# A change to a kernel

A Trainium2 kernel in raw Bass. Each change is traced through the code before it is run; then its result is given, and at the end why.

## The inputs

From the reference program:

~~~python
D_MODEL = 1024
BATCH = 1
SEQ = 256
DEPTH = 1
MEM_LEN = 256
SSM_WIDTH = 512
SSM_GROUP = 16
SSM_GROUPS = SSM_WIDTH // SSM_GROUP
SSM_STATE = 64
DSA_HEADS = 8
DSA_HEAD_DIM = 64
IDX_HEADS = 4
IDX_DIM = 64
IDX_TOPK_MAX = 256
Q_BLOCK = 128
MEM_HEADS = 4
MEM_HEAD_DIM = 128
N_BRANCHES = 3
ROPE_THETA = 10000.0
N_GROUPS = 4
EXPERTS_PER_GROUP = 8
N_EXPERTS = N_GROUPS * EXPERTS_PER_GROUP
TOP_K_EXPERTS = 2
EXPERT_FF = 512
EPS = 1e-6
IN_SPLITS = (SSM_WIDTH, DSA_HEADS * DSA_HEAD_DIM, DSA_HEAD_DIM, DSA_HEAD_DIM, IDX_HEADS * IDX_DIM, IDX_DIM, IDX_HEADS, MEM_HEADS * MEM_HEAD_DIM, N_BRANCHES * D_MODEL)
IN_COLS = sum(IN_SPLITS)
F32 = jnp.float32
DEPTH_2 = 2
SWA_HEADS = 8
SWA_KV_HEADS = 2
SWA_HEAD_DIM = 64
SWA_WINDOW = 128
SWA_BLOCK = 128
GLA_HEADS = 4
GLA_DK = D_MODEL // 2 // GLA_HEADS
GLA_DV = D_MODEL // GLA_HEADS
GLA_GATE_RANK = 16
GLA_TAU = 16.0
GLA_CHUNK = 64
D_FF = 2816
SWA_Q_W = SWA_HEADS * SWA_HEAD_DIM
SWA_KV_W = SWA_KV_HEADS * SWA_HEAD_DIM
def setup_inputs(seed=0):
    out = dict(first_inputs(seed))
    for name, value in second_inputs(seed + 1).items():
        if name != "x":
            out[name + "_2"] = value
    return out
def setup_inputs(seed=0):
    import zlib
    import numpy as np
    out = dict(_drawn_inputs(seed))
    spreads = {}
    factors = {'g_mem': 2.828,
     'lam_re': 8.0,
     'g_q': 3.005,
     'g_k': 4.494,
     'g_qm': 4.674,
     'g_km': 3.171,
     'b_group': 3.103,
     'b_expert': 3.42,
     'ffn1_norm_2': 4.233,
     'mix_norm_2': 3.057,
     'swa_q_norm_2': 8.0,
     'swa_k_norm_2': 8.0,
     'swa_sinks_2': 4.661,
     'gla_gate_bias_2': 2.988,
     'gla_out_norm_2': 6.419,
     'ffn2_norm_2': 5.13}
    for name, (base, spread) in spreads.items():
        noise = np.random.default_rng([zlib.crc32(name.encode()), seed]).standard_normal(out[name].shape)
        drawn = base * np.exp(spread * noise) if base else spread * noise
        out[name] = __import__('jax').numpy.asarray(drawn.astype(out[name].dtype))
    for name, factor in factors.items():
        out[name] = (out[name] * factor).astype(out[name].dtype)
    return out
~~~

## The kernel

This version passes the check below. Parts that the changes do not touch are left out, as marked.

~~~python
from contextlib import ExitStack
import numpy as np
import concourse.bass as bass
from concourse import mybir
F32 = mybir.dt.float32
F32R = mybir.dt.float32r
BF16 = mybir.dt.bfloat16
I32 = mybir.dt.int32
ALU = mybir.AluOpType
ACT = mybir.ActivationFunctionType
AX = mybir.AxisListType.X
P = 128
D = 1024
KB = D // P
SEQ = 256
NT = SEQ // P
# ... lines 17 to 23 left out
EXPERTS = 32
# ... lines 25 to 27 left out
EXTRA_TILES = (2 * SEQ) // (SLOTS + 1)
# ... lines 29 to 39 left out
GLA_CHUNK = 64
TOPK = SEQ // 4
# ... lines 42 to 47 stand in the diff
SCAN_PIECES = [(n, kh, t) for n in SCAN_PANELS for kh in range(2) for t in range(2)]
# ... lines 49 to 55 stand in the diff
VECTOR_STEPS_LAYER = 70
SCALAR_STEPS_LAYER = 40
VECTOR_STEPS_MOE = 14
class Order:
    def __init__(self):
        self.n, self.at, self.open, self.per = 0, {}, [], {}
    def event(self, name, by=1):
        assert name not in self.at, name
        self.at[name] = (self.n, tuple(x for x, _ in self.open))
# ... lines 65 to 71 left out
    def number(self, name, regs):
        n, loops = self.at[name]
        for x in loops:
            n = regs[x] * self.per[x] + n
        return n
# ... lines 77 to 93 left out
def plan():
    units, shape, tiles, split = Order(), {}, Order(), Order()
    marks = {s: Order() for s in SIGNALS}
    banks, fills, bank_of = [Order() for _ in range(8)], [], {}
    def unit(name, nk, w):
        units.event(name)
        shape[name] = (nk, w)
    def fill(name, b):
        banks[b].event(name)
        bank_of[name] = b
# ... lines 104 to 116 left out
    def mark(signal, *events):
        for e in events:
            marks[signal].event(e)
    def turn(tag, into, rows=False, gained=True, stats=True, split=True):
        parts = [(tag, hh, t) for hh in range(2) for t in range(2)]
        if rows:
            mark("rows", *parts)
        if gained and split:
            mark("gained", *parts)
        if split:
            mark("turned_hi", *parts)
        mark("turned", *parts)
        if stats:
            mark("rstd", tag)
        for b, (_, hh, t) in zip(into, parts):
            fill((tag + "T", hh, t), b)
    def panel(name, w=512, halves=2):
        for kh in range(halves):
# ... lines 135 to 140 left out
    turn("mem", (3, 0, 1, 2), split=False)
    mark("ssm_act", 0, 1); mark("ssm_vec", 0, 1); mark("ssm_params", "b")
    mark("ssm_weights", 0, 1)
    mark("trig", 0, 1, 2, 3)
    mark("angle", 0, 1, 2, 3)
# ... lines 146 to 151 stand in the diff
    mark("evacuated", ("glu", 0), ("glu", 1))
    mark("heads", "dq", "dk", "mq", "mk")
# ... lines 154 to 194 left out
    mark("heads_turned", ("mqT", 0), ("mkT", 0), ("mqT", 1), ("mkT", 1))
# ... lines 196 to 198 left out
    mark("gates", "ssm", "dsa", "mem")
    for i, br in enumerate(("ssm", "dsa", "mem")):
        for c in range(2):
# ... lines 202 to 208 stand in the diff
            fill(("wo", c, t), 4 + 2 * c + t)
    mark("residual", *(("wo", c, t) for c in range(2) for t in range(2)))
    mark("gained", *(("f", hh, t) for hh in range(2) for t in range(2)))
    mark("rstd", "f")
    for b, (hh, t) in enumerate((hh, t) for hh in range(2) for t in range(2)):
# ... lines 214 to 220 left out
        for kh in range(2 if w == 512 else 1):
# ... lines 222 to 389 left out
def bass_hybrid_moe_then_swa_gla(nc, A, out):
    units, unit_shape, banks, bank_of, marks, tiles, split = plan()
    unit_names = list(units.at)
    PRE_UNITS = unit_names.index((("wo", 1), 1)) + 1
    with ExitStack() as ctx:
        def sbuf(name, shape, dt=F32):
            return ctx.enter_context(nc.sbuf_tensor(name, shape, dt))
        def semaphore(name):
            return ctx.enter_context(nc.semaphore(name))
        def placed(name, shape, dt=F32):
            return -(-nc.sbuf_base // 32) * 32, sbuf(name, shape, dt)
        def view_at(name, shape, offset, dt):
            return nc.alloc_sbuf_tensor_at(name, shape, dt, offset=offset)
        at_raw, raw = placed("raw", [P, RAW, UNIT])
        at_hi, w_hi = placed("w_hi", [P, SPLIT, UNIT], F32R)
        at_lo, w_lo = placed("w_lo", [P, SPLIT, UNIT], F32R)
        raw_r = view_at("raw_r", [P, RAW, UNIT], at_raw, F32R)
        lo_f = view_at("lo_f", [P, SPLIT, UNIT], at_lo, F32)
        at_a, a_hi = placed("a_hi", [P, KB, SEQ], F32R)
# ... lines 409 to 419 stand in the diff
        C = sbuf("C", [P, C_SIZE])
        W_SIZE = 19304
# ... lines 422 to 453 left out
        def area(off, *shape):
            n = int(np.prod(shape))
            assert off + n <= W_SIZE, (off, shape)
            v = W[:, off:off + n]
            if len(shape) == 2:
                return v.rearrange("p (a b) -> p a b", b=shape[1])
            if len(shape) == 3:
                return v.rearrange("p (a b c) -> p a b c", b=shape[1], c=shape[2])
            if len(shape) == 4:
                return v.rearrange("p (a b c d) -> p a b c d", b=shape[1], c=shape[2], d=shape[3])
            return v
# ... lines 465 to 494 left out
        sc_a = xn[:, 0, 0:512].rearrange("p (a b) -> p a b", b=SEQ)
# ... lines 496 to 503 stand in the diff
        relu = area(o_P, 4, 2, SEQ)
# ... lines 505 to 513 left out
        W_r = view_at("W_r", [P, 8192 + 2 * UNIT], at_W + 4 * R_OFF, F32R)
# ... lines 515 to 518 left out
        pre_raw = ([(raw[:, i, :], raw_r[:, i, :]) for i in range(RAW)]
                   + [(lo_f[:, i, :], w_lo[:, i, :]) for i in range(SPLIT)])
# ... lines 521 to 527 stand in the diff
        spread = y_flat[1][:, 512:512 + SEQ]
        h_rows = [b[:, :, :].rearrange("p k s -> p (k s)").rearrange("p (t d) -> p t d", t=2) for b in (a_hi, a_lo)]
        low_g, low_u, sil_e, hid_e = (xn[:, i // 2, 512 * (i % 2):512 * (i % 2) + 512] for i in range(4))
        o = 1664
        before = area(o, P); o += P
# ... lines 533 to 547 left out
        extra = area(o, EXPERTS); o += 32
# ... lines 549 to 591 left out
        done = {s: semaphore(s) for s in SIGNALS}
        bank_filled = [semaphore(f"bank_filled{b}") for b in range(8)]
        bank_freed = [semaphore(f"bank_freed{b}") for b in range(8)]
        weights_loaded = [semaphore(f"weights_loaded{i}") for i in range(RAW)]
# ... lines 596 to 601 stand in the diff
        expert_lo = semaphore("expert_lo")
        expert_used = semaphore("expert_used")
        tables_loaded = semaphore("tables_loaded")
        x_loaded = semaphore("x_loaded")
        mem_loaded = semaphore("mem_loaded")
        const_loaded = semaphore("const_loaded")
        rows_loaded = semaphore("rows_loaded")
        par_loaded = semaphore("par_loaded")
        b_loaded = semaphore("b_loaded")
        c_loaded = semaphore("c_loaded")
        pos_loaded = semaphore("pos_loaded")
        zeroed = semaphore("zeroed")
        block2_loaded = semaphore("block2_loaded")
        wgl_loaded = semaphore("wgl_loaded")
        stored = semaphore("stored")
        vector_step = semaphore("vector_step")
        scalar_step = semaphore("scalar_step")
        pool_step = semaphore("pool_step")
        pe_step = semaphore("pe_step")
        class Engine:
# ... lines 622 to 624 left out
            def nth(self, signal, event):
                return marks[signal].number(event, self.regs) + 1
            def fills(self, name):
                return banks[bank_of[name]].number(name, self.regs) + 1
            def psum(self, name):
                return ps[:, bank_of[name], :]
            def slot(self, name):
                return units.at[name][0] % 3
            def view(self, buf, name, rows=None):
                nk, w = unit_shape[name]
                return buf[:, self.slot(name), 0:nk * w].rearrange("p (k n) -> p k n", n=w)
            def pre_slot(self, name):
                return (units.at[name][0] - PRE_UNITS) % PRE_RAW
# ... lines 638 to 643 stand in the diff
                for x in loops:
                    v = self.regs[x] * (units.per[x] // div * scale) + v
                return v
            def expert_number(self, name):
                return tiles.number(name, self.regs)
            def expert_raw(self, name):
                return moe_raw[tiles.at[name][0] % MOE_RAW]
# ... lines 651 to 667 left out
        def unit_source(name, regs):
            nk, w = unit_shape[name]
            def rows(m, kh, c0):
                return m[kh * nk * P:(kh + 1) * nk * P, c0:c0 + w].rearrange("(k p) n -> p k n", p=P)
            n0, n1 = name[0], name[1]
# ... lines 673 to 718 left out
        def period_units(k):
            which, q = k
            up, gate = which == "loop" or q < EXTRA_TILES - 1, which == "loop" or q < EXTRA_TILES - 2
# ... lines 722 to 742 left out
        def _(sp):
            E = Engine()
            sp.dma_start(x_sb[:, :, :], x_dram).then_inc(x_loaded, 16)
            def load(name):
                if E.regs:
                    sp.wait_ge(lo_split, E.unit_value(name) - (RAW - 1))
                sp.dma_start(E.view(raw, name), unit_source(name, E.regs)).then_inc(weights_loaded[E.slot(name)], 16)
# ... lines 750 to 757 left out
            def pre_load(name):
                n0 = units.at[name][0]
                if n0 >= PRE_RAW:
                    sp.wait_ge(unit_used, n0 + 1 - PRE_RAW)
                sp.dma_start(E.pre_view(name), unit_source(name, {})).then_inc(pre_loaded[E.pre_slot(name)], 16)
            for name in stretch1:
                pre_load(name)
            for i in range(RAW):
                sp.sem_inc(weights_loaded[i], 16 * len(range(i, PRE_UNITS, RAW)))
            def load_expert(name, half, e, ahead=None):
# ... lines 768 to 774 stand in the diff
                    sp.wait_ge(expert_used, E.expert_number((name, half)) + (ahead - (MOE_RAW - 1)))
                m = A[{"g": "w_gate", "u": "w_up", "d": "w_down"}[name[0]]][0]
                nk = UNIT // m.shape[2]
                rows = slice(half * nk * P, (half + 1) * nk * P)
                src = m[e, rows, :].rearrange("(p k) n -> p (k n)", k=nk)
                sp.dma_start(E.expert_raw((name, half))[0], src).then_inc(
                    expert_loaded[n0 % MOE_RAW], 16)
# ... lines 782 to 817 left out
            sp.wait_ge(done["residual"], marks["residual"].n)
            sp.dma_start(out_dram, x_sb[:, :, :]).then_inc(stored, 16)
            sp.wait_ge(stored, 16)
        @block.tensor
        def _(pe):
            E = Engine(counts_steps=True)
            nth, regs, step = E.nth, E.regs, E.step
            def bank(name):
                b = bank_of[name]
                if banks[b].at[name][0] > 0:
                    pe.wait_ge(bank_freed[b], banks[b].number(name, regs))
                return ps[:, b, :]
            def fill(ins, name):
                ins.then_inc(bank_filled[bank_of[name]], 1)
            def unit(name):
                pe.wait_ge(lo_split, E.unit_value(name) + 1)
                return E.view(w_hi, name), E.view(w_lo, name)
# ... lines 835 to 837 left out
                return pe.matmul(dst, a_l, b_h, start=False, stop=final, **kw)
            def close(name, dst, row=0, col=0):
# ... lines 840 to 846 stand in the diff
                        pe.wait_ge(done["turned"], nth("turned", (fresh, k0 // 4, t)))
                    for k in range(nk):
                        m = split_products(dst[t][:, 0:w], lhs[0][:, k0 + k, t * P:t * P + P],
                                           lhs[1][:, k0 + k, t * P:t * P + P], hi[:, k, :], lo[:, k, :],
                                           first and k == 0, final and k == nk - 1 and t == 0, skip_group_check=True)
                    if final and t == 0:
                        fill(m, fills[0])
                m.then_inc(unit_used, 1)
                if final:
                    close(fills[1], dst[1])
            def rows_panel(names, fills, lhs=(a_hi, a_lo), fresh=None):
                dst, k0 = [bank(f) for f in fills], 0
                for i, name in enumerate(names):
                    rows_unit(name, fills, dst, lhs, k0, i == 0, i == len(names) - 1, fresh)
                    k0 += unit_shape[name][0]
            def raw_unit(name):
                n0 = units.at[name][0]
                pe.wait_ge(pre_loaded[E.pre_slot(name)], n0 // PRE_RAW * 16 + 16)
                return E.pre_view(name)
            def raw_rows(names, fills, lhs=a_full, fresh=None):
                dst = [bank(f) for f in fills]
                k0, last = 0, len(names) - 1
                for i, name in enumerate(names):
                    nk, w = unit_shape[name]
                    b = raw_unit(name)
                    for t in range(2):
                        if fresh:
                            pe.wait_ge(done["turned"], nth("turned", (fresh, k0 // 4, t)))
                        for k in range(nk):
                            m = pe.matmul(dst[t][:, 0:w], lhs[:, k0 + k, t * P:t * P + P], b[:, k, :],
                                          start=i == k == 0, stop=i == last and k == nk - 1 and t == 0,
                                          skip_group_check=True)
                        if i == last and t == 0:
                            fill(m, fills[0])
                    m.then_inc(unit_used, 1)
                    k0 += nk
                close(fills[1], dst[1])
# ... lines 884 to 917 left out
            def columns_panel(names, fills, rhs=(a_hi, a_lo), m_blocks=4, m_width=P, fresh=None):
                dst, k0 = [bank(f) for f in fills], 0
                for i, name in enumerate(names):
                    hi, lo = unit(name)
                    nk = unit_shape[name][0]
# ... lines 923 to 949 left out
            def halves(n):
                return [(n, 0), (n, 1)]
# ... lines 952 to 993 left out
            def read_out(T):
# ... lines 995 to 999 left out
                pe.matmul(o_, cc[:, 1, T, :], s_out[:, T % 2, 1, :], start=False, stop=True, skip_group_check=True,
                          tile_position=(0, r)).then_inc(done["mixed"], 1)
# ... lines 1002 to 1017 left out
            read_out(SSM_TILES - 2)
            read_out(SSM_TILES - 1)
# ... lines 1020 to 1027 stand in the diff
            gate(2)
            for t in range(2):
                pe.wait_ge(done["heads"], nth("heads", "dq"))
                turn_blocks(("dqT", t), [q_sb[:, t, j * P:j * P + P] for j in range(4)])
                pe.wait_ge(done["heads"], nth("heads", "dk"))
                turn_blocks(("dkT", t), [kdup[:, 0, t, :], kdup[:, 1, t, :], kvi[:, t, 128:256], kvi[:, t, 256:384]])
            pe.wait_ge(done["heads_turned"], nth("heads_turned", ("dkT", 1)))
# ... lines 1035 to 1039 left out
            def attention(tag, pairs, q_of, k_of, v_of, pT, p_src, meanwhile):
                for t in range(2):
# ... lines 1042 to 1049 left out
                    for i in range(4):
                        heads = [i] if pairs == 2 else [2 * i, 2 * i + 1]
                        pe.wait_ge(done["probs_turned"], nth("probs_turned", (tag, t, heads[-1] // 2)))
# ... lines 1053 to 1057 left out
            pe.wait_ge(done["values"], nth("values", "dsa"))
# ... lines 1059 to 1061 left out
            pe.wait_ge(done["heads"], nth("heads", "mk"))
# ... lines 1063 to 1065 left out
            pe.wait_ge(done["heads_turned"], nth("heads_turned", ("mkT", 1)))
            def up_ssm(c):
                pe.wait_ge(done["branch"], nth("branch", "ssm"))
                raw_rows([("up", "ssm", c)], [("up", "ssm", c, t) for t in range(2)], y_full[:, 0])
            attention("mem", 2, lambda h, t: qT[:, h, t * P:t * P + P], lambda h: kT[:, h, :],
                      lambda h, s_: vm_sb[:, s_, h * P:h * P + P], probsT, probs, up_ssm)
            for i, br in ((1, "dsa"), (2, "mem")):
                pe.wait_ge(done["branch"], nth("branch", (br, 1)))
                for c in range(2):
# ... lines 1075 to 1081 stand in the diff
                for k in range(4):
                    m = pe.matmul(dst[:, k * P:k * P + P], gain["f"][:, 4 * h + k:4 * h + k + 1].broadcast_to([P, P]), ident,
# ... lines 1084 to 1089 left out
            def down(k, acc, nb):
                pe.wait_ge(done["hidden_turned"], nth("hidden_turned", (*k, 1)))
                for c in range(2):
                    hi, lo = unit(("d", k, c))
# ... lines 1094 to 1097 left out
                    m.then_inc(unit_used, 1)
# ... lines 1099 to 1137 left out
            def expert_rows(name, group, q, releases=False):
                dst = bank(name)
                for half in range(2):
                    pe.wait_ge(expert_lo, E.split_number((name, half)) + 1)
                    hi, lo = E.expert_hi((name, half)), E.expert_raw((name, half))[1]
# ... lines 1143 to 1169 left out
            def period(k, acc):
                which, q = k
                up, gate = which == "loop" or q < EXTRA_TILES - 1, which == "loop" or q < EXTRA_TILES - 2
# ... lines 1173 to 1364 left out
        def split_ahead(E, names, emit, name, extra):
            stop = min(names.index(name) + extra + 1, len(names))
            while E.cursor < stop:
                emit(names[E.cursor])
                E.cursor += 1
        @block.scalar
        def _(act):
            E = Engine(counts_steps=True)
            nth, regs, step, fills, psum = E.nth, E.regs, E.step, E.fills, E.psum
# ... lines 1374 to 1382 left out
            act.sem_inc(hi_split, PRE_UNITS)
            def hi(name, ahead=0):
                if regs:
# ... lines 1386 to 1391 stand in the diff
                if src is not None:
                    p_ = src(p_)
                act.activation(dst, p_, func, scale=scale).then_inc(bank_freed[bank_of[name]], 1)
                act.wait_ge(bank_freed[bank_of[name]], fills(name))
                if signal_event is not None:
                    act.sem_inc(done[signal], 1)
# ... lines 1398 to 1402 left out
            def stats(tag, src, junk):
# ... lines 1404 to 1407 left out
            def turned_hi(tag, full=None, to=a_hi):
                for hh in range(2):
                    for t in range(2):
                        at = (slice(None), slice(4 * hh, 4 * hh + 4), slice(t * P, t * P + P))
                        if full is not None:
                            act.wait_ge(done["gained"], nth("gained", (tag, hh, t)))
                            src = full[at]
                        else:
                            name = (tag + "T", hh, t)
                            act.wait_ge(bank_filled[bank_of[name]], fills(name))
                            src = psum(name).rearrange("p (k s) -> p k s", s=P)
                        act.activation(to[at], src, ACT.Copy).then_inc(done["turned_hi"], 1)
                        act.wait_ge(done["turned_hi"], nth("turned_hi", (tag, hh, t)))
# ... lines 1421 to 1447 left out
            act.activation(cc[:, 1], cc[:, 1], ACT.Copy, scale=-1.0).then_inc(scalar_step, 1)
# ... lines 1449 to 1451 left out
            stats("mem", xn, junk_mem)
            for i in range(2):
                copy_out(("ssmT", i), i, bb[:, i].rearrange("p j s -> p (j s)"), signal="ssm_weights")
            for i, (n, dst, w) in enumerate((("km", km_sb, 512), ("vm", vm_sb, 512), ("kvi", kvi, 452), ("q", q_sb, 512),
                                             ("qm", qm_sb, 512))):
                if i < 3:
                    tables(1 + i)
# ... lines 1459 to 1464 stand in the diff
            r32 = lambda i: rope_tmp[:, i].rearrange("p (t d) -> p t d", d=32)
            act.activation(rope1[:, 0, :, 0:32], r32(1), ACT.Sin, scale=-1.0, bias=half_pi).then_inc(scalar_step, 1)
            act.wait_ge(scalar_step, step.next())
            act.activation(rope1[:, 0, :, 32:64], r32(1), ACT.Sin, scale=-1.0, bias=half_pi).then_inc(scalar_step, 1)
            act.wait_ge(scalar_step, step.next())
            act.activation(rope1[:, 1, :, 0:32], r32(0), ACT.Sin, scale=-1.0).then_inc(scalar_step, 1)
            act.wait_ge(scalar_step, step.next())
# ... lines 1472 to 1479 stand in the diff
                    .then_inc(done["gelu"], 1)
                act.wait_ge(done["gelu"], nth("gelu", h))
            gate(0)
            for h in range(2):
                act.wait_ge(bank_filled[bank_of[("glu", h)]], fills(("glu", h)))
                p_ = psum(("glu", h)).rearrange("p (m s) -> p m s", s=SEQ)
# ... lines 1486 to 1491 stand in the diff
            act.activation(hr[:, 18:34], hr[:, 18:34], ACT.Exp, scale=-0.5).then_inc(scalar_step, 1)
            act.wait_ge(scalar_step, step.next())
            inverse_root("heads1", hs[:, 0:18], hr[:, 0:18], 64)
            gate(1)
            gate(2)
# ... lines 1497 to 1502 left out
            for t in range(2):
                for p in range(2):
                    act.wait_ge(bank_filled[bank_of[("isc", t, p)]], fills(("isc", t, p)))
# ... lines 1506 to 1508 left out
                    act.sem_inc(done["relued"], 1)
            gate(3)
            def attention(tag, pairs, pr, pT, meanwhile):
                for t in range(2):
# ... lines 1513 to 1527 left out
                    for p in range(pairs):
                        act.wait_ge(bank_filled[bank_of[(tag, "PT", t, p)]], fills((tag, "PT", t, p)))
                        p_ = psum((tag, "PT", t, p)).rearrange("p (h s q) -> p s h q", h=2, s=2)
                        act.activation(pT[:, :, 2 * p:2 * p + 2, :], p_, ACT.Copy).then_inc(bank_freed[bank_of[(tag, "PT", t, p)]], 1)
# ... lines 1532 to 1538 stand in the diff
                ts_ = slice(t * P, t * P + P)
                turned_out(("mqT", t), qT[:, :, ts_])
                turned_out(("mkT", t), kT[:, :, ts_])
            attention("mem", 2, probs, probsT, lambda t, when: None)
            for i, br in enumerate(("ssm", "dsa", "mem")):
# ... lines 1544 to 1564 stand in the diff
                act.activation(E.expert_hi(u), E.expert_raw(u)[0], ACT.Copy).then_inc(expert_hi, 1)
            act.wait_ge(done["residual"], nth("residual", ("wo", 1, 1)))
            stats("f", x_sb, junk_f)
            for t in range(2):
                act.wait_ge(done["normed"], nth("normed", t))
                act.activation(h_rows[0][:, t], xn[:, t], ACT.Copy).then_inc(done["row_hi"], 1)
                act.wait_ge(done["row_hi"], nth("row_hi", t))
            def silu(k, dst, w, prior, r):
                for t in range(2):
                    if prior is not None:
                        act.wait_ge(done["hidden"], nth("hidden", (*prior, t)))
                    act.wait_ge(bank_filled[bank_of[(*k, "g", t)]], fills((*k, "g", t)))
# ... lines 1577 to 1579 left out
                    act.sem_inc(done["silu"], 1)
# ... lines 1581 to 1607 left out
            def period(k):
                which, q = k
                up, gate = ("u", k) in period_units(k), ("g", k) in period_units(k)
# ... lines 1611 to 1811 left out
        def _(dve):
            E = Engine(counts_steps=True)
            nth, regs, step, fills, psum = E.nth, E.regs, E.step, E.fills, E.psum
            tt, ts, stt = dve.tensor_tensor, dve.tensor_scalar, dve.scalar_tensor_tensor
            def lo(name, ahead=0):
# ... lines 1817 to 1825 left out
            def turned(tag, g=None, full=None, to=(a_hi, a_lo), between=None):
                parts = [(hh, t) for hh in range(2) for t in range(2)]
                at = lambda hh, t: (slice(None), slice(4 * hh, 4 * hh + 4), slice(t * P, t * P + P))
                def rest(hh, t):
                    dve.wait_ge(done["turned_hi"], nth("turned_hi", (tag, hh, t)))
                    tt(to[1][at(hh, t)], full[at(hh, t)], to[0][at(hh, t)].bitcast(F32), ALU.subtract)\
                        .then_inc(done["turned"], 1)
                    dve.wait_ge(done["turned"], nth("turned", (tag, hh, t)))
                for i, (hh, t) in enumerate(parts):
                    name = (tag + "T", hh, t)
                    dve.wait_ge(bank_filled[bank_of[name]], fills(name))
                    p_ = psum(name).rearrange("p (k s) -> p k s", s=P)
                    if g is not None:
                        tt(full[at(hh, t)], p_, g[:, 4 * hh:4 * hh + 4].unsqueeze(2).broadcast_to([P, 4, P]), ALU.mult)\
                            .then_inc(bank_freed[bank_of[name]], 1)
                        dve.wait_ge(bank_freed[bank_of[name]], fills(name))
                        dve.sem_inc(done["gained"], 1)
                        if i > 0:
                            rest(*parts[i - 1])
                        if i == 2 and between:
                            ahead(between, 0)
                    else:
                        dve.wait_ge(done["turned_hi"], nth("turned_hi", (tag, hh, t)))
                        tt(to[1][at(hh, t)], p_, to[0][at(hh, t)].bitcast(F32), ALU.subtract)\
                            .then_inc(bank_freed[bank_of[name]], 1)
                        dve.wait_ge(bank_freed[bank_of[name]], fills(name))
                        dve.sem_inc(done["turned"], 1)
                if g is not None:
                    rest(*parts[3])
# ... lines 1855 to 1864 left out
                        dve.sem_inc(done["turned"], 1)
# ... lines 1866 to 1944 left out
                dve.sem_inc(done["u_rows"], 1)
# ... lines 1946 to 1966 left out
            for T in range(SSM_TILES):
# ... lines 1968 to 1971 left out
                dve.wait_ge(bank_filled[bank_of[("bu", T)]], fills(("bu", T)))
# ... lines 1973 to 1980 left out
                tt(sc_a[:, 1], sc_a[:, 1], sc_b[:, 0], ALU.subtract).then_inc(vector_step, 1)
                dve.wait_ge(vector_step, step.next())
                if T >= 2:
                    dve.wait_ge(done["rotated"], nth("rotated", T - 2))
                r_ = par[:, 9, T:T + 1].broadcast_to([P, SEQ])
                dve.tensor_tensor_scan(s_rot[:, T % 2, 0], r_, sc_a[:, 0], 0.0, ALU.mult, ALU.add).then_inc(vector_step, 1)
# ... lines 1987 to 1992 stand in the diff
                for j in range(2):
                    ins = stt(out=y_g[:, 2 * h + j], in0=u_f[:, 2 * h + j], scalar=d_skip[:, 2 * h + j:2 * h + j + 1],
                              in1=p_[:, j * SEQ:j * SEQ + SEQ], op0=ALU.mult, op1=ALU.add)
                    if j == 1:
                        ins.then_inc(bank_freed[bank_of[("y", h)]], 1)
                        dve.wait_ge(bank_freed[bank_of[("y", h)]], fills(("y", h)))
                        dve.sem_inc(done["gelu_in"], 1)
# ... lines 2000 to 2002 left out
            dve.wait_ge(done["evacuated"], nth("evacuated", ("glu", 1)))
            tt(y_full[:, 0], y_full[:, 1], u_f[:, :, :], ALU.mult).then_inc(done["branch"], 1)
            dve.wait_ge(done["branch"], nth("branch", "ssm"))
# ... lines 2006 to 2067 left out
            dve.sem_inc(done["heads"], 1)
# ... lines 2069 to 2075 left out
            dve.tensor_copy(vpad[:, :, 1, 64:128], kvi[:, :, 64:128]).then_inc(done["values"], 1)
# ... lines 2077 to 2103 left out
            def attention(tag, pairs, scale, bias, pr, slot):
                n = 2 * pairs
                for t in range(2):
# ... lines 2107 to 2137 left out
                    at = (slice(None), slot, slice(0, 4), slice(t * P, t * P + P))
# ... lines 2139 to 2144 left out
                    dve.sem_inc(done["branch"], 1)
            attention("dsa", 4, 0.125, key_bias, probs, 1)
            attention("mem", 2, float(P) ** -0.5, None, probs, 2)
            for i, br in enumerate(("ssm", "dsa", "mem")):
                for c in range(2):
                    dve.wait_ge(done["gates"], nth("gates", br))
                    for t in range(2):
                        dve.wait_ge(bank_filled[bank_of[("up", br, c, t)]], fills(("up", br, c, t)))
# ... lines 2153 to 2157 left out
                        else:
# ... lines 2159 to 2161 left out
                            if i == 2:
                                ins.then_inc(done["rows"], 1)
                                dve.wait_ge(done["rows"], nth("rows", ("m", c, t)))
# ... lines 2165 to 2170 stand in the diff
            ts(group_at, iota[:, 0:TILE_GROUPS], float(SLOTS * GROUP_TILES), None, ALU.mult).then_inc(vector_step, 1)
            dve.wait_ge(vector_step, step.next())
# ... lines 2173 to 2184 left out
            def residual(tag_of, event, scale=None):
                for c in range(2):
                    for t in range(2):
                        name = tag_of(c, t)
                        dve.wait_ge(bank_filled[bank_of[name]], fills(name))
# ... lines 2190 to 2206 left out
                    dve.sem_inc(done["gained"], 1)
# ... lines 2208 to 2236 left out
            def hidden_turned(k, nb):
                for t in range(2):
                    dve.wait_ge(bank_filled[bank_of[(*k, "hT", t)]], fills((*k, "hT", t)))
                    p_ = psum((*k, "hT", t)).rearrange("p (i s) -> p i s", s=P)[:, 0:nb]
                    at = (slice(None), 0, slice(0, nb), slice(t * P, t * P + P))
# ... lines 2242 to 2307 left out
            def places():
# ... lines 2309 to 2314 left out
                rows = lambda v: v.unsqueeze(1).broadcast_to([P, 2, EXPERTS])
# ... lines 2316 to 2423 left out
            def period(k, tile):
                which, q = k
                up, gate = ("u", k) in period_units(k), ("g", k) in period_units(k)
# ... lines 2427 to 2437 left out
                at = slot_id[:, column(tile)]
# ... lines 2439 to 2587 left out
                dve.tensor_copy(vpad2[:, :, :, 1, 64:128], v4).then_inc(done["values"], 1)
# ... lines 2589 to 2696 left out
        def _(pool):
# ... lines 2698 to 2716 left out
            def lo(name):
                pool.wait_ge(hi_split, E.unit_value(name) + 1)
                pool.tensor_tensor(E.view(w_lo, name), E.view(raw, name), E.view(w_hi, name).bitcast(F32), ALU.subtract)\
                    .then_inc(lo_split, 1)
            for T in range(SSM_TILES):
                pool.wait_ge(done["scanned"], nth("scanned", T))
# ... lines 2723 to 2728 left out
                if T >= 2:
                    pool.wait_ge(done["mixed"], nth("mixed", T - 2))
                pool.tensor_tensor(s_out[:, T % 2, 0], s_[:, 0], sc_p[:, 1], ALU.subtract).then_inc(pool_step, 1)
# ... lines 2732 to 2737 stand in the diff
            pool.dma_start(reset, A["reset"].partition_broadcast(P)).then_inc(block2_loaded, 16)
            pool.dma_start(gla_mask, A["gla_mask"]).then_inc(block2_loaded, 16)
            with pool.Fori(0, LAYERS) as l:
                E.regs["layer"] = l
                pool.wait_ge(lo_split, E.unit_value(stretch_l1[0]))
                for name in stretch_l1:
                    lo(name)
                pool.wait_ge(lo_split, E.unit_value(("kva", 0)))
# ... lines 2746 to 2765 left out
def packed_inputs(a):
    def columns(v):
        return v.reshape(-1, P).T
    def rows(v):
# ... lines 2770 to 2811 left out
~~~

## The check

Each version is built for the chip and then run in the instruction-level simulator with its race detector on. The run must end, and the outputs must be finite and agree with the reference within bounds. A version can fail by a data race, a semaphore race, a deadlock, NaN or inf, wrong values, a read of memory that it has not written, or a refusal by the build. The simulator fills memory that was never written with NaN and refuses most reads of bytes that still belong to an earlier tile.

## Change 1, to the kernel above

~~~diff
--- before.py
+++ after.py
@@ -42,6 +42,7 @@
 RAW = 3
 SPLIT = 3
 PRE_RAW = 6
+PRE_SPLIT = [(n, kh) for n in [("gate", c) for c in range(1, 6)] + [("wo", c) for c in range(2)] for kh in range(2)]
 UNIT = 2048
 IN1 = dict(u=(0, 512), q=(512, 512), kvi=(1024, 452), qm=(1476, 512), gate=(1988, 3072))
 SCAN_PANELS = ("km", "vm", "kvi", "q", "qm")
@@ -49,7 +50,7 @@
 IN2 = dict(qa=(0, 512), kva=(512, 256), qb=(768, 512), kb=(1280, 512), vb=(1792, 1024),
            rb=(2816, 1024), glr=(3840, 16), ga=(3856, 1024), gb=(4880, 1024))
 SIGNALS = ("meansq rstd rows gained turned_hi turned ssm_act ssm_vec ssm_params ssm_weights trig angle rope_angle "
-           "rope_trig u_rows scanned rotated mixed gelu_in gelu evacuated heads heads_turned values "
+           "rope_trig u_rows scanned rotated mixed gate_rows gelu_in gelu evacuated heads heads_turned values "
            "relued maxed exped probs probs_turned branch gates residual route_in route silu hidden "
            "hidden_turned masks places spots tables normed row_hi row_lo picked gathered gathered_act lower summed gated "
            "expert_hidden expert_turned spread out_hi out_split scattered gate_ln decay decay_exp decayed gk_turned masked state columns").split()
@@ -146,6 +147,7 @@
     mark("rope_angle", 0); mark("rope_trig", 0)
     mark("u_rows", 0, 1)
     mark("scanned", *range(SSM_TILES)); mark("rotated", *range(SSM_TILES)); mark("mixed", *range(SSM_TILES))
+    mark("gate_rows", "hi", "lo")
     mark("gelu_in", 0, 1); mark("gelu", 0, 1)
     mark("meansq", "heads1"); mark("rstd", "heads1")
     mark("evacuated", *((n, t) for n in SCAN_PANELS for t in range(2)))
@@ -202,7 +204,7 @@
             unit(("up", br, c), 4, 512)
             for t in range(2):
                 fill(("up", br, c, t), 4 * ((i + 1) % 2) + 2 * c + t)
-    turn("m", (0, 1, 2, 3), rows=True, gained=False, stats=False, split=False)
+    turn("m", (0, 1, 2, 3), rows=True, gained=False, stats=False)
     for c in range(2):
         panel(("wo", c))
         for t in range(2):
@@ -409,11 +411,11 @@
         at_al, a_lo = placed("a_lo", [P, KB, SEQ], F32R)
         at_y, y_hi = placed("y_hi", [P, 3, 4, SEQ], F32R)
         at_yl, y_lo = placed("y_lo", [P, 3, 4, SEQ], F32R)
-        gates1 = view_at("gates1", [P, NT, 6, 512], at_hi, F32)
         a_full = view_at("a_full", [P, KB, SEQ], at_a, F32)
         y_full = view_at("y_full", [P, 3, 4, SEQ], at_y, F32)
         m_full = view_at("m_full", [P, KB, SEQ], at_yl, F32)
-        s_out = view_at("s_out", [P, 2, 2, SEQ], at_al, F32)
+        s_out = view_at("s_out", [P, 2, 2, SEQ], at_yl + 4 * 2 * 4 * SEQ, F32)
+        g_hi, g_lo = y_lo[:, 0:2].rearrange("p a k s -> p (a k) s"), a_lo
         x_sb = sbuf("x_sb", [P, NT, D])
         xn = sbuf("xn", [P, NT, D])
         C_SIZE = 1064
@@ -496,8 +498,9 @@
         sc_b = xn[:, 0, 512:1024].rearrange("p (a b) -> p a b", b=SEQ)
         sc_p = xn[:, 1, 0:512].rearrange("p (a b) -> p a b", b=SEQ)
         o = base1
-        qT = area(o + 6144, 4, SEQ)
-        kT = area(o + 7168, 4, SEQ)
+        gates1 = area(o, NT, 6, 512); o += 6144
+        qT = area(o, 4, SEQ); o += 1024
+        kT = area(o, 4, SEQ); o += 1024
         key_bias = area(o_q, 2, SEQ)
         vpad = area(o_q + 512, 2, 2, P)
         o_P = o; probs = area(o, 8, SEQ); o += 2048
@@ -521,7 +524,7 @@
         moe_raw = ([(area(R_OFF + 8192 + UNIT * i, UNIT), W_r[:, 8192 + UNIT * i:8192 + UNIT * i + UNIT]) for i in range(2)]
                    + pre_raw)
         y_flat = [b[:, :, :, :].rearrange("p a k s -> p (a k s)") for b in (y_hi, y_lo)]
-        moe_hi = [y_flat[1][:, 1024:1024 + UNIT]] + [w_hi[:, (PRE_UNITS + i) % SPLIT, :] for i in (2, 0, 1)]
+        moe_hi = [y_flat[1][:, 1024:1024 + UNIT]] + [w_hi[:, (len(PRE_SPLIT) + i) % SPLIT, :] for i in (2, 0, 1)]
         out_parts = y_flat[0][:, 0:D].rearrange("p (c n) -> p c n", c=2)
         out_hi, out_lo = out_parts[0:SLOTS], out_parts[SLOTS:P]
         pick = y_flat[1][:, 0:512].rearrange("p (t s) -> p t s", t=2)
@@ -596,6 +599,8 @@
         hi_split = semaphore("hi_split")
         lo_split = semaphore("lo_split")
         unit_used = semaphore("unit_used")
+        pre_hi = semaphore("pre_hi")
+        pre_lo = semaphore("pre_lo")
         pre_loaded = [semaphore(f"pre_loaded{i}") for i in range(PRE_RAW)]
         expert_loaded = [semaphore(f"expert_loaded{i}") for i in range(MOE_RAW)]
         expert_hi = semaphore("expert_hi")
@@ -638,6 +643,10 @@
             def pre_view(self, name):
                 nk, w = unit_shape[name]
                 return pre_raw[self.pre_slot(name)][0][:, 0:nk * w].rearrange("p (k n) -> p k n", n=w)
+            def pre_halves(self, name):
+                nk, w = unit_shape[name]
+                hi, lo = w_hi[:, PRE_SPLIT.index(name) % SPLIT], pre_raw[self.pre_slot(name)][1]
+                return [v[:, 0:nk * w].rearrange("p (k n) -> p k n", n=w) for v in (hi, lo)]
             def unit_value(self, name, div=1, scale=1):
                 n, loops = units.at[name]
                 v = (n // div) * scale
@@ -768,7 +777,7 @@
                 n0 = tiles.at[(name, half)][0]
                 if ahead is None:
                     if n0 < 2:
-                        sp.wait_ge(done["branch"], marks["branch"].number("ssm", {}) + 1)
+                        sp.wait_ge(done["rows"], marks["rows"].number(("m", 1, 1), {}) + 1)
                     else:
                         sp.wait_ge(unit_used, PRE_UNITS + 1 - PRE_RAW + n0 - 2)
                 else:
@@ -840,7 +849,11 @@
                 fill(pe.matmul(dst[row:row + 1, col:col + 1], zero_b[:, 0:1], zero_b[:, 0:1], start=False, stop=True,
                                skip_group_check=True, tile_position=(0, row)), name)
             def rows_unit(name, fills, dst, lhs, k0, first, final, fresh=None):
-                hi, lo = unit(name)
+                if name in PRE_SPLIT:
+                    pe.wait_ge(pre_lo, PRE_SPLIT.index(name) + 1)
+                    hi, lo = E.pre_halves(name)
+                else:
+                    hi, lo = unit(name)
                 nk, w = unit_shape[name]
                 for t in range(2):
                     if fresh:
@@ -1020,8 +1033,9 @@
             for h in range(2):
                 close(("y", h), y_dst[h], 96, SEQ)
             def gate(c):
-                raw_rows(halves(("gate", c)), [("gate", c, t) for t in range(2)])
-            gate(0)
+                pe.wait_ge(done["gate_rows"], nth("gate_rows", "lo"))
+                rows_panel(halves(("gate", c)), [("gate", c, t) for t in range(2)], (g_hi, g_lo))
+            raw_rows(halves(("gate", 0)), [("gate", 0, t) for t in range(2)])
             pe.wait_ge(done["gelu"], nth("gelu", 1))
             raw_columns([("glu", 0)], [("glu", 0), ("glu", 1)], y_full[:, 1])
             gate(1)
@@ -1075,7 +1089,7 @@
                     raw_rows([("up", br, c)], [("up", br, c, t) for t in range(2)], y_full[:, i])
             turn_rows("m")
             for c in range(2):
-                raw_rows(halves(("wo", c)), [("wo", c, t) for t in range(2)], fresh="m")
+                rows_panel(halves(("wo", c)), [("wo", c, t) for t in range(2)], fresh="m")
             turn_residual("f", "wo")
             for h in range(2):
                 dst = bank(("gain_row", h))
@@ -1386,6 +1400,14 @@
                     act.wait_ge(unit_used, E.unit_value(name) + (ahead - (SPLIT - 1)))
                 act.wait_ge(weights_loaded[E.slot(name)], 16 + E.unit_value(name, 3, 16) + ahead // 3 * 16)
                 act.activation(E.view(w_hi, name), E.view(raw, name), ACT.Copy).then_inc(hi_split, 1)
+            def pre_hi_(name):
+                n0 = PRE_SPLIT.index(name)
+                if n0 >= SPLIT:
+                    act.wait_ge(unit_used, E.unit_value(PRE_SPLIT[n0 - SPLIT]) + 1)
+                act.wait_ge(pre_loaded[E.pre_slot(name)], units.at[name][0] // PRE_RAW * 16 + 16)
+                act.activation(E.pre_halves(name)[0], E.pre_view(name), ACT.Copy).then_inc(pre_hi, 1)
+            def pre_ahead(name, extra=1):
+                split_ahead(E, PRE_SPLIT, pre_hi_, name, extra)
             def copy_out(name, signal_event, dst, src=None, func=ACT.Copy, scale=1.0, signal="evacuated"):
                 act.wait_ge(bank_filled[bank_of[name]], fills(name))
                 p_ = psum(name)
@@ -1459,6 +1481,11 @@
                 for t in range(2):
                     copy_out((n, t), (n, t), dst[:, t, 0:w], lambda p_: p_[:, 0:w],
                              scale=r_of["mem" if n in ("km", "vm") else "x"][:, t:t + 1])
+                if n == "vm":
+                    act.wait_ge(unit_used, E.unit_value(("vm", 1)) + 1)
+                    act.wait_ge(done["turned"], nth("turned", ("x", 1, 1)))
+                    act.activation(g_hi, a_full[:, :, :], ACT.Copy).then_inc(done["gate_rows"], 1)
+                    act.wait_ge(done["gate_rows"], nth("gate_rows", "hi"))
             act.wait_ge(done["rope_angle"], nth("rope_angle", 0))
             act.activation(rope_tmp[:, 1], rope_tmp[:, 0], ACT.Abs).then_inc(scalar_step, 1)
             act.wait_ge(scalar_step, step.next())
@@ -1472,8 +1499,11 @@
             act.activation(rope1[:, 1, :, 32:64], r32(0), ACT.Sin).then_inc(done["rope_trig"], 1)
             act.wait_ge(done["rope_trig"], nth("rope_trig", 0))
             def gate(c):
+                if c > 0:
+                    pre_ahead((("gate", c), 1), int(c < 5))
                 for t in range(2):
                     copy_out(("gate", c, t), None, gates1[:, t, c, :], scale=r_of["x"][:, t:t + 1])
+            pre_ahead((("gate", 1), 0), 1)
             for h in range(2):
                 act.wait_ge(done["gelu_in"], nth("gelu_in", h))
                 act.activation(y_full[:, 1, 2 * h:2 * h + 2], y_g[:, 2 * h:2 * h + 2], ACT.Gelu_apprx_tanh)\
@@ -1486,6 +1516,7 @@
                 act.activation(u_f[:, 2 * h:2 * h + 2], p_, ACT.Sigmoid).then_inc(bank_freed[bank_of[("glu", h)]], 1)
                 act.wait_ge(bank_freed[bank_of[("glu", h)]], fills(("glu", h)))
                 act.sem_inc(done["evacuated"], 1)
+            pre_ahead((("gate", 2), 0), 0)
             act.wait_ge(done["meansq"], nth("meansq", "heads1"))
             act.activation(hr[:, 18:34], hs[:, 18:34], ACT.Ln, scale=1.0 / P, bias=eps).then_inc(scalar_step, 1)
             act.wait_ge(scalar_step, step.next())
@@ -1532,7 +1563,9 @@
                         act.wait_ge(bank_freed[bank_of[(tag, "PT", t, p)]], fills((tag, "PT", t, p)))
                         act.sem_inc(done["probs_turned"], 1)
             def with_gate(t, when):
-                if when == 1:
+                if when == 0:
+                    pre_ahead((("gate", 4 + t), 1), 1 - t)
+                else:
                     gate(4 + t)
             attention("dsa", 4, probs, probsT, with_gate)
             for t in range(2):
@@ -1544,21 +1577,16 @@
                 act.activation(gates1[:, :, 2 * i:2 * i + 2, :], gates1[:, :, 2 * i:2 * i + 2, :], ACT.Sigmoid).then_inc(done["gates"], 1)
                 act.wait_ge(done["gates"], nth("gates", br))
             act.dma_start(iota, A["head_rows"][0:SEQ].partition_broadcast(P)).then_inc(tables_loaded, 16)
-            for hh in range(2):
-                for t in range(2):
-                    name = ("mT", hh, t)
-                    act.wait_ge(bank_filled[bank_of[name]], fills(name))
-                    act.activation(a_full[:, 4 * hh:4 * hh + 4, t * P:t * P + P],
-                                   psum(name).rearrange("p (k s) -> p k s", s=P), ACT.Copy).then_inc(bank_freed[bank_of[name]], 1)
-                    act.wait_ge(bank_freed[bank_of[name]], fills(name))
-                    act.sem_inc(done["turned"], 1)
+            pre_ahead((("wo", 1), 0), 0)
+            turned_hi("m")
+            pre_ahead((("wo", 1), 1), 0)
             def expert_rounded(name, half, ahead=0, back=6):
                 u = (name, half)
                 n0 = tiles.at[u][0]
                 if n0 == 2:
-                    act.wait_ge(unit_used, E.unit_value(("vm", 1)) + 1)
+                    act.wait_ge(unit_used, E.unit_value((("gate", 5), 1)) + 1)
                 elif n0 < 4:
-                    act.wait_ge(done["rows"], nth("rows", ("m", 1, 1)))
+                    act.wait_ge(unit_used, PRE_UNITS - 2 + {0: 0, 1: 1, 3: 2}[n0])
                 else:
                     act.wait_ge(expert_used, E.expert_number(u) + (ahead + 1 - back))
                 act.wait_ge(expert_loaded[n0 % MOE_RAW], E.expert_landed(u, ahead))
@@ -1987,6 +2015,9 @@
                 dve.wait_ge(vector_step, step.next())
                 dve.tensor_tensor_scan(s_rot[:, T % 2, 1], r_, sc_a[:, 1], 0.0, ALU.mult, ALU.add).then_inc(done["scanned"], 1)
                 dve.wait_ge(done["scanned"], nth("scanned", T))
+            dve.wait_ge(done["gate_rows"], nth("gate_rows", "hi"))
+            tt(g_lo[:, :, :], a_full[:, :, :], g_hi.bitcast(F32), ALU.subtract).then_inc(done["gate_rows"], 1)
+            dve.wait_ge(done["gate_rows"], nth("gate_rows", "lo"))
             for h in range(2):
                 dve.wait_ge(bank_filled[bank_of[("y", h)]], fills(("y", h)))
                 p_ = psum(("y", h))
@@ -2165,6 +2196,7 @@
                             else:
                                 ins.then_inc(vector_step, 1)
                                 dve.wait_ge(vector_step, step.next())
+            turned("m")
             dve.wait_ge(tables_loaded, 16)
             ts(tile_at, iota[:, 0:TILES], float(SLOTS), None, ALU.mult).then_inc(vector_step, 1)
             dve.wait_ge(vector_step, step.next())
@@ -2732,6 +2764,10 @@
                 pool.wait_ge(pool_step, step.next())
                 pool.tensor_tensor(s_out[:, T % 2, 1], s_[:, 1], sc_p[:, 0], ALU.add).then_inc(done["rotated"], 1)
                 pool.wait_ge(done["rotated"], nth("rotated", T))
+            for i, name in enumerate(PRE_SPLIT):
+                pool.wait_ge(pre_hi, i + 1)
+                hi, lo_ = E.pre_halves(name)
+                pool.tensor_tensor(lo_, E.pre_view(name), hi.bitcast(F32), ALU.subtract).then_inc(pre_lo, 1)
             pool.wait_ge(done["residual"], nth("residual", ("wo", 1, 1)))
             pool.dma_start(rope2, A["rope2"].rearrange("(t p) (a d) -> p t a d", p=P, d=64)).then_inc(block2_loaded, 16)
             pool.dma_start(swa_bias, A["swa_bias"].rearrange("(t p) s -> p t s", p=P)).then_inc(block2_loaded, 16)
~~~

### Trace

1. Hunks in order.
- `PRE_SPLIT` is 14 names: gate 1..5 and wo 0..1, two halves each.
- `SIGNALS` and `plan` gain `gate_rows` ("hi", "lo"). `turn("m")` now also marks `turned_hi`.
- `gates1` leaves `w_hi` for `W`. `s_out` leaves `a_lo` for `y_lo`. `g_hi` is `y_lo[:, 0:2]` and `g_lo` is `a_lo`. `qT`, `kT` and `probs` are laid out after `gates1`.
- The `moe_hi` slots are now counted from `len(PRE_SPLIT)`. Semaphores `pre_hi` and `pre_lo` and the helper `pre_halves` are new.
- SP's wait for expert tiles 0 and 1 changes to `rows`.
- PE: `rows_unit` branches on `PRE_SPLIT`; gates 1..5 and wo use split products.
- ACT: `pre_hi_`, `pre_ahead`, the `g_hi` copy, `turned_hi("m")`, new `expert_rounded` waits.
- DVE: the `g_lo` subtract and `turned("m")`. Pool: 14 low-half subtracts.

2. Does `gate_rows` count correctly? "hi" is number 0 and "lo" number 1. ACT increments to 1. DVE waits for 1, increments to 2 and waits for 2. PE waits for 2. ACT's own wait for 1 can be met only by its own increment, because DVE's comes after it. No ambiguous wait arises.

3. Who fills `g_hi`, and over what? ACT writes y_lo floats 0..2047 after `unit_used` covers `("vm", 1)` and `turned` covers `("x", 1, 1)`. Its source `a_full` is therefore complete. `m_full` shares the bytes; its last readers are the km and vm units, which the wait for `("vm", 1)` covers. PE has then finished reading `m_full`. `g_lo` is all of `a_lo`, 8 x 256 floats, the shape of `a_full`. Its old tenant `s_out` now starts at byte 4*2*4*256 = 8192, float 2048, and takes 2*2*256 = 1024 floats, ending at 3072, exactly the end of `y_lo`. It does not meet `g_hi`.

4. Could `s_out` or `a_lo` collide with another view? Lines 515 to 518 and the junk buffers are left out. The printed views show none live there.

5. Split slots. Index i uses w_hi slot i % 3. Index 0 goes to slot 0 with no wait; index 3 waits for the use of (gate 1, 0); index 13, slot 1, waits for the use of index 10, (wo 0, 0). ACT waits `pre_loaded`, writes high, and raises `pre_hi`. Pool waits i+1, subtracts in place into the F32R view of the same raw slot, and raises `pre_lo`. PE waits index+1. The next DMA into the slot waits until the unit six back is used, which follows PE's read and hence ACT's and Pool's. Pool touches only SBUF, as the Trainium skill's PSUM page requires of GpSimd. In place, each element is read before its own write, with the same partitions and step.

6. Does the ACT order deadlock with PE? The first `pre_ahead` stops at 2: indices 0 and 1, needing only loads. With the first gate 0 unit called g, (gate 1, 1) is g+4, and its load waits for g-2. After glu: index 2. `gate(1)`: stop 3, nothing new. `gate(2)`: stop 5, indices 3 and 4, needing both halves of gate 1 used. `gate(3)`: stop 7, indices 5 and 6, needing gate 2. PE has no pending ACT dependency in those places. PE's call of `gate(3)` is left out; it must follow the `isc` products, as ACT's copy does.

7. In dsa attention, `when == 0` at t=0 stops at 9: indices 7 and 8 need gate 3 used. At t=1 it stops at 10: index 9 needs (gate 4, 0), already copied out. `gate(5)` asks stop 9+0+1 = 10, nothing new. The `else` assumes that `when` is 0 or 1; the call sites are in left-out lines.

8. The wo units. ACT reaches stop 13 after all three sigmoids: indices 10, 11, 12 need (gate 4, 1), (gate 5, 0), (gate 5, 1). Counting 13 units for gates and glu and 6 for up, wo starts at g+19. The load of (wo 1, 0), g+21, waits for g+15, the first dsa up unit. PE runs that once `branch` and freed banks allow, and neither waits for a wo split. No cycle. Index 13 comes after `turned_hi("m")` and needs (wo 0, 0) used, which needs DVE's `turned("m")`; DVE reaches it directly after the branch sum.

9. PSUM for `mT`: ACT copies a part to `a_hi` and raises `turned_hi`. DVE waits for it, then reads the same bank, frees it and raises `turned`. The two reads do not overlap, so the bank-collision rule of the Trainium skill's PSUM page holds. The old ACT increments of `turned` are removed, so there is one increment per mark. PE waits `(m, k0 // 4, t)` with k0 = 0 and 4: present.

10. Does expert rounding overwrite a live high half? (14+2)%3 = 1, 14%3 = 2, 15%3 = 0, so `moe_hi` is y_lo, slot 1, slot 2, slot 0. The mapping in `expert_hi` is left out; the waits fit tile 2 to y_lo, tile 3 to slot 1, tile 0 to slot 2 and tile 1 to slot 0. Tile 0 waits PRE_UNITS-2, the use of (wo 0, 1), index 11, slot 2. Tile 1 waits one more, index 12, slot 0. Tile 3 waits PRE_UNITS, index 13, slot 1. All match. Between the helper's end and ACT's `residual` wait no call stands, so `m_full` in y_lo is dead too.

11. The `W` layout. `gates1` takes base1..+6143, `qT` and `kT` stay at +6144 and +7168, and `probs` moves to +8192. `base1` and the following areas are left out, so the total against 19304 cannot be formed. `relu`, at `o_P`, is written after `isc`, which follows the DVE heads and `branch` ssm. SP's expert tiles at R_OFF+8192 now wait for the last `rows`, after the last reads of gates and probabilities. Gate 0 is written into base1 after both gelus, when the y banks are read; whether a scan or rope buffer lies there is not printed.

12. `E.cursor` serves `PRE_SPLIT` as well as later lists. Its initial value and resets are in left-out lines; each printed list needs its own start.

13. The riskiest new access is the early gate write at `base1`. Printed order puts it after the gelus, and probabilities have moved away. The slot reuse of `w_hi` is closed by the `unit_used` waits. No printed line yields a race, cycle or wrong operand, so the forecast is a pass, with unseen layout and cursor as the remaining doubt.

Verdict before the run: it passes the check (chance of passing: 72 in 100).

### Result

The version passed the check. It also gave the right result on a Trainium2 chip.

## Why change 1 passed

A near version deadlocked:

~~~text
DeadlockException: Deadlock detected!
simulate(): machine quiescent with 23 timeline(s) still parked — deadlock:
  core 0 I-117: parked on SemWait { wait: SyncWait { sync_type: semaphore, id: 186, ant_name: Some("unit_used"), wait_mode: sem_ge_imm, wait_value: Some(26), wait_reg: None }, receive_overhead_ns: 0 }
  core 0 I-12690: parked on SemWait { wait: SyncWait { sync_type: semaphore, id: 187, ant_name: Some("pre_hi"), wait_mode: sem_ge_imm, wait_value: Some(11), wait_reg: None }, receive_overhead_ns: 35 }
[cut]
~~~

From that version to this one:

~~~diff
--- before.py
+++ after.py
@@ -1499,7 +1499,7 @@
             act.activation(rope1[:, 1, :, 32:64], r32(0), ACT.Sin).then_inc(done["rope_trig"], 1)
             act.wait_ge(done["rope_trig"], nth("rope_trig", 0))
-            def gate(c, extra=1):
+            def gate(c):
                 if c > 0:
-                    pre_ahead((("gate", c), 1), extra)
+                    pre_ahead((("gate", c), 1), int(c < 5))
                 for t in range(2):
                     copy_out(("gate", c, t), None, gates1[:, t, c, :], scale=r_of["x"][:, t:t + 1])
@@ -1565,5 +1565,5 @@
             def with_gate(t, when):
                 if when == 0:
-                    pre_ahead((("gate", 4 + t), 1), 1)
+                    pre_ahead((("gate", 4 + t), 1), 1 - t)
                 else:
                     gate(4 + t)
~~~

The tightest place is how far ACT splits ahead during dsa attention. `pre_ahead((("gate", 4 + t), 1), 1 - t)` at t = 1 gives stop 9 + 0 + 1 = 10, so index 9, `(("gate", 5), 1)`, is the last split. `int(c < 5)` keeps `gate(5)` at stop 10 too.

With the near version's extra of 1 the stop is 11, so ACT also takes index 10, `(("wo", 0), 0)`. Its load must pass `sp.wait_ge(unit_used, n0 + 1 - PRE_RAW)`. Units from the first gate 0 unit g put it at g+19, so it needs g+13, `("up", "ssm", 0)`, used. PE runs that unit in `up_ssm`, inside mem attention, after dsa attention, which needs `probs_turned` from the stalled ACT. That is a cycle.

The message fits. `pre_hi` 11 is Pool's `pre_hi, i + 1` for index 10. `unit_used` 26 is likely SP's load wait: with g = 12, n0 = 31 and 31 + 1 - 6 = 26. g = 12 assumes two `u` units and ten scan-panel units before gate 0. In this version index 10 is split after the sigmoids, past both attentions. The deciding rule is the code's: a load six units ahead needs a unit that PE reaches only after ACT goes on.

The trace in hindsight. The forecast was right. Step 7 decided it with stop 9 + 0 + 1 = 10 at t = 1, and step 8 placed the wo splits after the sigmoids. Recounted: `PRE_SPLIT` indices, the stops 2, 3, 3, 5, 7, 9, 10, 13, unit g+19 for the first wo, the expert slots 1, 2, 0 and the `s_out` end at float 3072.

Step 7 did not test one more unit ahead, which is the near version's failure. Steps 4, 6, 7, 10, 11 and 12 rested partly on left-out lines: views, PE's gate(3) call, the `with_gate` call sites, `expert_hi`, `base1` and the cursor. The check's pass settles these doubts for the simulator, and the right result on a Trainium2 chip is separate evidence for that run.

To carry over. When an engine splits weights ahead from a reused raw ring, compute the last index each call emits and which earlier unit its load waits for, then check that the consumer can use that unit before the splitting engine's next signal.
